# A change to a kernel

A Trainium2 kernel in Tile for eight cores. Each change is traced through the code before it is run; then its result is given, and at the end why.

## The inputs

From the reference program:

~~~python
D_MODEL = 1024
BATCH = 1
SEQ = 1024
DEPTH = 1
DEC_BATCH = 1
DEC_SEQ = 256
PAST_LEN = 128
D_PLE = 256
D_CONV = D_MODEL // 2
D_RWKV = D_MODEL // 2
HEAD_SIZE = 64
N_HEADS = D_RWKV // HEAD_SIZE
LORA_W = 64
LORA_A = 64
LORA_G = 128
D_FF = 11 * D_MODEL // 4
NORM_EPS = 1e-6
GN_EPS = HEAD_SIZE * 1e-5
IN_SIZES = (D_CONV, D_CONV, D_CONV, D_RWKV, D_RWKV, D_RWKV,
            LORA_W + LORA_A, LORA_W + LORA_A, LORA_G, D_MODEL, D_MODEL)
IN_COLS = sum(IN_SIZES)
kernel_name = 'hybrid_bidir_conv_rwkv7_encoder'
_drawn_inputs = setup_float32
def setup_float32(seed: int = 0) -> dict:
    key = jax.random.key(0)
    ks = iter(jax.random.split(key, 48))
    L = DEPTH
    def nrm(shape, scale):
        return scale * jax.random.normal(next(ks), shape, jnp.float32)
    def gain(shape):
        return 1.0 + nrm(shape, 0.05)
    return {
        'x_prompt': nrm((BATCH, SEQ, D_MODEL), 1.0),
        'x_sample': nrm((DEC_BATCH, DEC_SEQ, D_MODEL), 1.0),
        'p_prompt': nrm((DEPTH, BATCH, SEQ, D_PLE), 1.0),
        'p_sample': nrm((DEPTH, DEC_BATCH, DEC_SEQ, D_PLE), 1.0),
        'norm_mix_pre': gain((L, D_MODEL)),
        'norm_mix_post': gain((L, D_MODEL)),
        'norm_ffn_pre': gain((L, D_MODEL)),
        'norm_ffn_post': gain((L, D_MODEL)),
        'norm_ple_post': gain((L, D_MODEL)),
        'w_in': nrm((L, D_MODEL, IN_COLS), D_MODEL ** -0.5),
        'conv_w': nrm((L, 3, D_CONV), 3 ** -0.5),
        'conv_b': nrm((L, D_CONV), 0.02),
        'w_branch_a': nrm((L, D_CONV, D_MODEL), D_CONV ** -0.5),
        'shift_mu': jax.random.uniform(next(ks), (L, 2, LORA_W + LORA_A), jnp.float32, 0.2, 0.8),
        'decay_w0': -3.0 + nrm((L, 2, D_RWKV), 1.5),
        'decay_w2': nrm((L, 2, LORA_W, D_RWKV), 0.1),
        'iclr_a0': nrm((L, 2, D_RWKV), 0.5),
        'iclr_a2': nrm((L, 2, LORA_A, D_RWKV), LORA_A ** -0.5),
        'gate_g2': nrm((L, LORA_G, D_RWKV), LORA_G ** -0.5),
        'k_k': 0.85 + nrm((L, D_RWKV), 0.05),
        'k_a': 1.0 + nrm((L, D_RWKV), 0.05),
        'r_k': nrm((L, N_HEADS, HEAD_SIZE), 0.1),
        'gn_w': gain((L, D_RWKV)),
        'gn_b': nrm((L, D_RWKV), 0.02),
        'w_branch_b': nrm((L, D_RWKV, D_MODEL), D_RWKV ** -0.5),
        'w_out': nrm((L, D_MODEL, D_MODEL), D_MODEL ** -0.5),
        'w_up': nrm((L, D_MODEL, 2 * D_FF), D_MODEL ** -0.5),
        'ffn_conv_w': nrm((L, 3, 2 * D_FF), 3 ** -0.5),
        'ffn_conv_b': nrm((L, 2 * D_FF), 0.02),
        'w_down': nrm((L, D_FF, D_MODEL), D_FF ** -0.5),
        'w_ple': nrm((L, D_PLE, D_MODEL), D_PLE ** -0.5),
        'w_ple_gate': nrm((L, D_MODEL, D_MODEL), D_MODEL ** -0.5),
    }
def setup_float32(seed=0):
    import zlib
    import numpy as np
    out = dict(_drawn_inputs(seed))
    spreads = {}
    factors = {'conv_b': 4.466,
     'decay_w2': 3.699,
     'k_k': 3.633,
     'k_a': 3.395,
     'gn_w': 3.322,
     'gn_b': 8.0,
     'ffn_conv_b': 3.845}
    for name, (base, spread) in spreads.items():
        noise = np.random.default_rng([zlib.crc32(name.encode()), seed]).standard_normal(out[name].shape)
        drawn = base * np.exp(spread * noise) if base else spread * noise
        out[name] = __import__('jax').numpy.asarray(drawn.astype(out[name].dtype))
    for name, factor in factors.items():
        out[name] = (out[name] * factor).astype(out[name].dtype)
    return out
def setup_inputs():
    return {k: jnp.asarray(v).astype(jnp.bfloat16) for k, v in setup_float32(0).items()}
~~~

## The kernel

This version passes the check below. Parts that the changes do not touch are left out, as marked.

~~~python
import contextlib
import math
import ml_dtypes
import numpy as np
import concourse.bass as bass
from concourse import mybir
from concourse.replica_groups import CoreAddress, get_dma_mask_from_physical, logical_to_physical_core_id
BF = mybir.dt.bfloat16
F32 = mybir.dt.float32
I32 = mybir.dt.int32
ACT = mybir.ActivationFunctionType
ALU = mybir.AluOpType
AX = mybir.AxisListType
P = 128
KO = 8
CDEC = math.exp(-0.5)
UW = 1288
NL = 166
LH = 168
NF = 164
def input_shard_spec():
    h8 = ("core_a", "core_b", "hbm")
# ... lines 23 to 42 left out
    def put(name, a):
        nonlocal off
        a = np.asarray(a, dtype=np.float32).reshape(128, -1)
        cols[name] = (off, off + a.shape[1])
        parts.append(a)
        off += a.shape[1]
# ... lines 49 to 71 left out
def _mask_table():
    m = np.ones((8, 40, 1), dtype=np.float32)
    m[0, 0:2] = 0
    m[7, 2:4] = 0
    m[0, 4:6] = 0
    m[7, 38:40] = 0
    return m.reshape(8 * 40, 1).astype(ml_dtypes.bfloat16)
def kernel(tc, ins, outs):
    nc = tc.nc
    V, S, G, T, SY = nc.vector, nc.scalar, nc.gpsimd, nc.tensor, nc.sync
# ... lines 82 to 84 left out
    CW = ctab.shape[1]
    pid_s = nc.sync.partition_id()
    RG = [list(range(8))]
    def preload(name):
        tc.keep_in_program_order(S.preload_act_table_set(name))
    def tt(eng, out, a, b, op):
        return eng.tensor_tensor(out, a, b, op)
    with (
        tc.sbuf_pool(name="pers", bufs=1) as pp,
        tc.sbuf_pool(name="wts", bufs=1) as wp,
        tc.psum_pool(name="ps", bufs=1) as psp,
        contextlib.ExitStack() as ctx,
    ):
        cyc = [0]
        def psw(shape, dt=F32):
            return psp.tile(shape, dt, name="psw", tag="w", bufs=5)
        def psd(shape, dt=F32):
            return psp.tile(shape, dt, name="psd", tag="d", bufs=3)
        def psx(shape, dt=F32):
            cyc[0] += 1
            return psw(shape, dt) if cyc[0] % 8 < 5 else psd(shape, dt)
        ct = pp.tile([P, CW], BF, name="ct")
        def cc(name):
            a, b = ccol[name]
            return ct[:, a:b]
        ident = cc("ident")
        u_own = pp.tile([P, KO, LH], BF, name="u_own")
        yb = pp.tile([P, 4, NL], BF, name="yb", tag="yb")
        tg = pp.tile([P, 16, NL], BF, name="tg")
        ma = pp.tile([P, KO, NL], BF, name="ma")
        xe = pp.tile([P, KO, LH], BF, name="xe")
        xo = xe[:, :, 1:167]
        pT = pp.tile([P, 2, NF], BF, name="pT")
        vec = pp.tile([P, 58], F32, name="vec")
        fcv = pp.tile([P, 4, 44], F32, name="fcv")
        send = pp.tile([P, 8, NL], BF, name="send")
        recv = pp.tile([P, 8, NL], BF, name="recv")
        bcon = pp.tile([P, 4], F32, name="bcon")
        V.memset(bcon[:, 0:1], 1e-6)
        V.memset(bcon[:, 1:2], -0.5)
        V.memset(bcon[:, 2:3], 64e-5)
        G.memset(send[:], 0.0)
        WB = 5
        wq = []
        def wblk(src3, parts=P, pool=None, tag="wblk", bufs=WB, after=None, eng=None):
            t = (pool or wp).tile([P, 4096], BF, name="wblk", tag=tag, bufs=bufs)
            a, b = src3.shape[1], src3.shape[2]
            if after is not None:
                G.tensor_copy(t[0:1, 0:1], after) if eng is G else S.copy(t[0:1, 0:1], after)
            v = t[0:parts, 0:a * b].rearrange("p (a b) -> p a b", a=a)
            nc.sync.dma_start(out=v, in_=src3)
            return v
        w_in = ins["w_in"][0]
        def win_cols(c0, n):
            return w_in[:, c0:c0 + n].rearrange("(ko ki) n -> ki ko n", ki=P)
        kp_cm = tc.sbuf_pool(name="wkv", bufs=1, side="left")
        kp = kp_cm.__enter__()
        ka_cm = tc.sbuf_pool(name="wkva", bufs=1, side="right")
        ka = ka_cm.__enter__()
        if True:
            uT = kp.tile([P, KO, 1280], BF, name="uT", tag="U20")
            xab = kp.tile([P, 2, 1024], BF, name="xab", tag="X0")
            xa, xb = xab[:, 0, :], xab[0:40, 1, :]
            mk = ka.tile([40, 1], BF, name="mk")
            xpd, xsd = ins["x_prompt"][0], ins["x_sample"][0]
            nc.sync.dma_start(out=xa, in_=xpd[bass.ds(pid_s * 128, 128), :])
            nc.scalar.dma_start(out=ct[:, 0:2 * P], in_=cdram[:, 0:2 * P])
            nc.sync.dma_start(out=xb[0:2, :], in_=xpd[bass.ds((pid_s * 128 + 1022) % 1024, 2), :])
            nc.sync.dma_start(out=xb[2:4, :], in_=xpd[bass.ds((pid_s * 128 + 128) % 1024, 2), :])
            nc.sync.dma_start(out=xb[4:6, :], in_=xsd[bass.ds((pid_s * 32 + 254) % 256, 2), :])
            nc.sync.dma_start(out=xb[6:38, :], in_=xsd[bass.ds(pid_s * 32, 32), :])
            nc.sync.dma_start(out=xb[38:40, :], in_=xsd[bass.ds((pid_s * 32 + 32) % 256, 2), :])
            nc.sync.dma_start(out=mk[:], in_=mdram[bass.ds(pid_s * 40, 40), :])
            v1 = ka.tile([64, P], BF, name="v1")
            nc.scalar.dma_start(out=v1[0:8, :], in_=ins["norm_mix_pre"][0].rearrange("(r c) -> r c", c=P))
            nc.scalar.dma_start(out=v1[56:58, :], in_=ins["shift_mu"][0])
            wA = kp.tile([P, KO, 576], BF, name="wA", tag="W10")
            nc.scalar.dma_start(out=wA[:, :, 192:576], in_=win_cols(3072, 384))
            preload("natural_log_exp_and_others")
            xs = kp.tile([P, 10, 1024], BF, name="xs", tag="B20")
            for i in range(10):
                src = ins["x_prompt"][0, 128 * i:128 * (i + 1), :] if i < 8 else ins["x_sample"][0, 128 * (i - 8):128 * (i - 7), :]
                nc.sync.dma_start(out=xs[:, i, :], in_=src)
                if i == 1:
                    for q in range(3):
                        nc.sync.dma_start(
                            out=wA[:, :, 64 * q:64 * q + 64],
                            in_=w_in[:, bass.ds(pid_s * 64 + (1536 + 512 * q), 64)].rearrange("(ko ki) n -> ki ko n", ki=P),
                        )
            nc.sync.dma_start(out=ct[:, 2 * P:], in_=cdram[:, 2 * P:])
            for nm, r0, n in (("norm_mix_post", 8, 8), ("norm_ffn_pre", 16, 8),
                              ("norm_ffn_post", 24, 8), ("norm_ple_post", 32, 8), ("conv_b", 52, 4)):
                nc.gpsimd.dma_start(out=v1[r0:r0 + n, :], in_=ins[nm][0].rearrange("(r c) -> r c", c=P))
            nc.gpsimd.dma_start(out=v1[40:52, :], in_=ins["conv_w"][0].rearrange("t (r c) -> (t r) c", c=P))
            hb = kp.tile([P, 5, 64], BF, name="hb")
            for q, nm in enumerate(("k_k", "k_a", "r_k", "gn_w", "gn_b")):
                src = ins[nm][0:1, 0, :] if nm == "r_k" else ins[nm][0:1, :]
                nc.sync.dma_start(out=hb[:, q, :], in_=src.to_broadcast([P, 64]))
            wl2 = ka.tile([P, 2, P], BF, name="wl2")
            brow = ka.tile([P, 2, 2, 64], BF, name="brow")
            V.memset(wl2[:], 0.0)
            V.memset(brow[:], 0.0)
            nc.sync.dma_start(out=wl2[0:64, :, 0:64], in_=ins["decay_w2"][0].rearrange("d k n -> k d n"))
            nc.sync.dma_start(out=wl2[64:128, :, 64:128], in_=ins["iclr_a2"][0].rearrange("d k n -> k d n"))
            nc.sync.dma_start(out=brow[0:1, :, 0, :], in_=ins["decay_w0"][0:1, :, :])
            nc.sync.dma_start(out=brow[0:1, :, 1, :], in_=ins["iclr_a0"][0:1, :, :])
            g2 = ka.tile([P, 64], BF, name="g2")
            nc.sync.dma_start(out=g2[:], in_=ins["gate_g2"][0])
            v2 = ka.tile([44, 4, P], BF, name="v2")
            nc.sync.dma_start(out=v2[:, 0:3, :], in_=ins["ffn_conv_w"][0].rearrange("t (r c) -> r t c", c=P))
            nc.sync.dma_start(out=v2[:, 3, :], in_=ins["ffn_conv_b"][0].rearrange("(r c) -> r c", c=P))
            wz = ka.tile([P, 512], BF, name="wz")
            V.memset(wz[:], 0.0)
            pz = psd([P, 512])
            for _ in range(24):
                T.matmul(pz[:], wz[:, 0:P], wz[:], start=True, stop=True)
            pv = psd([P, 64], BF)
            T.transpose(pv[:, 0:58], v1[0:58, :], ident[0:58, 0:58])
            V.tensor_copy(vec[:], pv[:, 0:58])
            with tc.high_priority():
                V.tensor_scalar(xb, xb, mk[:, 0:1], None, ALU.mult)
            xgs = kp.tile([P, 2, KO, LH], BF, name="xgs", tag="X1")
            xg, sqo = xgs[:, 0], xgs[:, 1]
            gpre = vec[:, 0:8].unsqueeze(2)
            pt = psd([P, KO, P], BF)
            pt2 = psd([P, KO, 40], BF)
            for ko in range(KO):
                V.tensor_scalar(wA[:, ko, 192:576], wA[:, ko, 192:576], vec[:, ko:ko + 1], None, ALU.mult)
            omu = kp.tile([P, 2], F32, name="omu")
            V.tensor_scalar(omu[:], vec[:, 56:58], -1.0, 1.0, ALU.mult, ALU.add)
            with tc.high_priority():
                for ko in range(KO):
                    T.transpose(pt[:, ko, :], xa[:, ko * P:(ko + 1) * P], ident)
                for ko in range(KO):
                    T.transpose(pt2[:, ko, :], xb[:, ko * P:(ko + 1) * P], ident[0:40, 0:40])
                S.copy(xe[:, :, 2:130], pt[:])
                S.copy(xe[:, :, 130:168], pt2[:, :, 2:40])
                V.tensor_copy(xe[:, :, 0:2], pt2[:, :, 0:2])
            ps = psd([P, LH])
            zps = psd([P, 3, LH])
            with tc.high_priority():
                for h in range(2):
                    hs_ = slice(4 * h, 4 * h + 4)
                    tt(V, sqo[:, hs_, :], xe[:, hs_, :], xe[:, hs_, :], ALU.mult)
                for d in range(3):
                    for ko in range(KO):
                        T.matmul(zps[:, d, :], wA[:, ko, 192 + 128 * d:320 + 128 * d], xe[:, ko, :], start=ko == 0, stop=ko == KO - 1)
                    if d == 1:
                        for ko in range(KO):
                            T.matmul(ps[:], cc("ones"), sqo[:, ko, :], start=ko == 0, stop=ko == KO - 1)
            rso = ka.tile([P, LH], F32, name="rso")
            zn = ka.tile([P, 3, LH], F32, name="zn", tag="th", bufs=2)
            zs = ka.tile([P, 3, NF], BF, name="zs")
            zq = ka.tile([P, 2, NF], F32, name="zq", tag="th", bufs=2)
            with tc.high_priority():
                S.activation(rso[:], ps[:], ACT.Ln, bias=bcon[:, 0:1], scale=1.0 / 1024)
                S.activation(rso[:], rso[:], ACT.Exp, scale=-0.5)
                tt(V, zn[:], zps[:], rso[:].unsqueeze(1).to_broadcast([P, 3, LH]), ALU.mult)
                for d in range(2):
                    sh = 1 if d == 0 else 3
                    S.activation(zq[:, d, :], zn[:, d, 2:166], ACT.Copy, scale=omu[:, d:d + 1])
                    V.scalar_tensor_tensor(zs[:, d, :], zn[:, d, sh:sh + NF], vec[:, 56 + d:57 + d], zq[:, d, :], ALU.mult, ALU.add)
                S.activation(zs[0:64, 0:2, :], zs[0:64, 0:2, :], ACT.Tanh)
                S.activation(zs[:, 2, :], zn[:, 2, 2:166], ACT.Tanh, scale=0.5)
                V.tensor_scalar(zs[:, 2, :], zs[:, 2, :], 0.5, 0.5, ALU.mult, ALU.add)
            zr = ka.tile([P, 8, 3, NF], BF, name="zr")
            with tc.collective(replica_groups=RG, shared_outs=[zr[:]], sems=1) as cx:
                (zsem,) = cx.sems
                inc = cx.remote_dma_broadcast_einops(zr[:].rearrange("p r a f -> p r (a f)"), zs[:].rearrange("p a f -> p (a f)"), remote_sem=zsem, repeat="R p f -> S p R f")
                cx.wait_inc(zsem, inc, acquire=[zr[:]])
            wAs = wA
            for ko in range(KO):
                V.tensor_scalar(wA[:, ko, 0:192], wA[:, ko, 0:192], vec[:, ko:ko + 1], None, ALU.mult)
            ss = kp.tile([P, 10], F32, name="ss")
            rs = kp.tile([P, 10], F32, name="rs")
            rkv = kp.tile([P, 10, 3, 64], BF, name="rkv")
            r_ = rkv[:, :, 0, :]
            k_ = rkv[:, :, 1, :]
            v_ = rkv[:, :, 2, :]
            sig = ka.tile([P, 10, 2, 2, 64], BF, name="sig")
            kkr = ka.tile([P, 10, 64], BF, name="kkr")
            kka = ka.tile([P, 10, 64], BF, name="kka")
            k1 = ka.tile([P, 10, 64], BF, name="k1")
            sq = ka.tile([P, 10, 64], F32, name="sq", tag="sq")
            bv = kp.tile([P, 10, 64], BF, name="bv")
            s10 = ka.tile([P, 10], F32, name="s10")
            rk10 = ka.tile([P, 10], F32, name="rk10")
            b10 = kp.tile([P, 10], F32, name="b10")
            nb = ka.tile([P, 10, 2, 64], BF, name="nb")
            kd = ka.tile([P, 10, 2, 64], BF, name="kd")
            nkk = ka.tile([P, 10, 64], BF, name="nkk")
            asig = sig[:, :, :, 1, :]
            eR = kp.tile([P, 4, 10, 2, 64], BF, name="eR", tag="Z")
            PQKR = ka.tile([P, 4, 10, 2, 64], BF, name="PQKR")
            Q2 = kp.tile([P, 10, 2, 64], BF, name="Q2")
            K2 = kp.tile([P, 10, 2, 64], BF, name="K2")
            X = [kp.tile([P, 2, 10, P], BF, name=f"X{q}", tag=f"X{q}") for q in range(2)]
            TT = kp.tile([P, 10, 4, P], BF, name="TT", tag="W10")
            GM = kp.tile([P, 2, 10, 4, P], BF, name="GM", tag="B20")
            def hbc(q, a, b):
                return hb[:, q, :].unsqueeze(1).to_broadcast([P, b - a, 64])
            def p_rkv(i2s):
                pss = []
                for i2 in i2s:
                    for i in (2 * i2, 2 * i2 + 1):
                        junk = ka.tile([P, 1024], BF, name="junk", tag="junk", bufs=1)
                        S.activation(junk[:], xs[:, i, :], ACT.Square, accum_out=ss[:, i:i + 1])
                        pt = psw([P, KO, P], BF)
                        for ko in range(KO):
                            T.transpose(pt[:, ko, :], xs[:, i, ko * P:(ko + 1) * P], ident)
                        V.tensor_copy(uT[:, :, 128 * i:128 * i + P], pt[:])
                    ps = psw([P, 2, 192])
                    for h in range(2):
                        c0 = 128 * (2 * i2 + h)
                        for ko in range(KO):
                            T.matmul(ps[:, h, :], uT[:, ko, c0:c0 + P], wA[:, ko, 0:192], start=ko == 0, stop=ko == KO - 1)
                    pss.append(ps)
                a, b = 2 * i2s[0], 2 * i2s[-1] + 2
                ms2 = ka.tile([P, b - a], F32, name="ms2", tag="ms2", bufs=2)
                V.tensor_scalar(ms2[:], ss[:, a:b], 1.0 / 1024, 1e-6, ALU.mult, ALU.add)
                tt(G, rs[:, a:b], ms2[:], bcon[:, 1:2].to_broadcast([P, b - a]), ALU.pow)
                for i in range(a, b):
                    ro, ri = rkv[:, i, :, :].rearrange("p q n -> p (q n)"), pss[(i - a) // 2][:, i % 2, :]
                    if i % 2:
                        V.tensor_scalar(ro, ri, rs[:, i:i + 1], None, ALU.mult)
                    else:
                        S.activation(ro, ri, ACT.Copy, scale=rs[:, i:i + 1])
            def zl(i, d):
                if i < 8:
                    return zr[:, i, d, 0:128]
                return zsm[:, d, 4 * (i - 8):4 * (i - 7), :].rearrange("p a b -> p (a b)")
            def p_lora(i2s):
                for i2 in i2s:
                    ps = psw([P, 2, 2, 128]) if i2 < 2 else psd([P, 2, 2, 128])
                    for h in range(2):
                        for d in range(2):
                            T.matmul(ps[:, h, d, :], zl(2 * i2 + h, d), wl2[:, d, :], start=True, stop=False)
                            T.matmul(ps[:, h, d, :], cc("ones"), brow[:, d, :, :].rearrange("p a b -> p (a b)"), start=False, stop=True)
                    th = ka.tile([P, 512], F32, name="th", tag="th", bufs=2)
                    S.activation(th[:], ps[:].rearrange("p a b c -> p (a b c)"), ACT.Tanh, scale=0.5)
                    V.tensor_scalar(sig[:, 2 * i2:2 * i2 + 2].rearrange("p i d a n -> p (i d a n)"),
                                    th[:], 0.5, 0.5, ALU.mult, ALU.add)
            def p_kk(a, b):
                n = b - a
                kr = kkr[:, a:b, :]
                tt(V, kr, k_[:, a:b], hbc(0, a, b), ALU.mult)
                tt(V, sq[:, a:b, :], kr, kr, ALU.mult)
                V.tensor_reduce(s10[:, a:b], sq[:, a:b, :], AX.X, ALU.add)
                V.tensor_scalar(s10[:, a:b], s10[:, a:b], 1e-24, None, ALU.max)
                tt(G, rk10[:, a:b], s10[:, a:b], bcon[:, 1:2].to_broadcast([P, n]), ALU.pow)
                tt(V, kr, kr, rk10[:, a:b].unsqueeze(2).to_broadcast([P, n, 64]), ALU.mult)
                V.tensor_scalar(nkk[:, a:b, :], kr, -1.0, None, ALU.mult)
                tt(V, kka[:, a:b, :], k_[:, a:b], hbc(1, a, b), ALU.mult)
                tt(V, k1[:, a:b, :], k_[:, a:b], kka[:, a:b, :], ALU.subtract)
            def p_dec(a, b):
                for i0 in range(a, b, 4):
                    n = min(4, b - i0)
                    for q, (nm, sc) in enumerate((("tri_i", -CDEC), ("tri_x", -CDEC), ("tri_s", -CDEC))):
                        ps = psw([P, 4, 2, 64])
                        for d in range(2):
                            T.matmul(ps[:, 0:n, d, :], cc(nm + str(d)), sig[:, i0:i0 + n, d, 0, :], start=True, stop=True)
                        dst = eR[:, q, i0:i0 + n].rearrange("p i d n -> p (i d n)")
                        srcp = ps[:, 0:n].rearrange("p i d n -> p (i d n)")
                        S.activation(dst, srcp, ACT.Exp, scale=sc)
                        if q == 0:
                            S.activation(eR[:, 3, i0:i0 + n].rearrange("p i d n -> p (i d n)"), srcp, ACT.Exp, scale=CDEC)
            def p_prod(a, b):
                for d in range(2):
                    tt(V, nb[:, a:b, d, :], nkk[:, a:b], asig[:, a:b, d, :], ALU.mult)
                    tt(V, PQKR[:, 0, a:b, d, :], nb[:, a:b, d, :], eR[:, 3, a:b, d, :], ALU.mult)
                    tt(V, kd[:, a:b, d, :], kka[:, a:b], asig[:, a:b, d, :], ALU.mult)
                    tt(V, kd[:, a:b, d, :], kd[:, a:b, d, :], k1[:, a:b], ALU.add)
                    tt(V, PQKR[:, 1, a:b, d, :], kd[:, a:b, d, :], eR[:, 3, a:b, d, :], ALU.mult)
                    tt(V, PQKR[:, 2, a:b, d, :], kkr[:, a:b], eR[:, 1, a:b, d, :], ALU.mult)
                    tt(V, PQKR[:, 3, a:b, d, :], r_[:, a:b], eR[:, 0, a:b, d, :], ALU.mult)
            def p_tt(a, b):
                for c2 in range(a // 2, b // 2):
                    pt = psw([P, 2, 4, P], BF)
                    for h in range(2):
                        for q in range(4):
                            T.transpose(pt[:, h, q, :], PQKR[:, q, 2 * c2 + h].rearrange("p d n -> p (d n)"), ident)
                    if c2 % 2:
                        S.copy(TT[:, 2 * c2:2 * c2 + 2], pt[:])
                    else:
                        V.tensor_copy(TT[:, 2 * c2:2 * c2 + 2], pt[:])
            def p_gram(c):
                for d in range(2):
                    sl = slice(64 * d, 64 * d + 64)
                    ps = psw([P, 4, P])
                    rhs = TT[sl, c, 2:4, :].rearrange("p q t -> p (q t)")
                    T.matmul(ps[:, 0:2, :].rearrange("p q t -> p (q t)"), TT[sl, c, 0, :], rhs, start=True, stop=True)
                    T.matmul(ps[:, 2:4, :].rearrange("p q t -> p (q t)"), TT[sl, c, 1, :], rhs, start=True, stop=True)
                    gmo, pso = GM[:, d, c].rearrange("p q t -> p (q t)"), ps[:].rearrange("p q t -> p (q t)")
                    if c >= 4 and d == 1:
                        S.copy(gmo, pso)
                        tt(V, gmo, gmo, cc("mask1"), ALU.mult)
                    elif c >= 4:
                        tt(V, gmo, pso, cc("mask0"), ALU.mult)
                    elif (c + d) % 2 == 0:
                        tt(V, gmo, pso, cc("mask" + str(d)), ALU.mult)
                    else:
                        S.copy(gmo, pso)
                        tt(G, gmo, gmo, cc("mask" + str(d)), ALU.mult)
            p_rkv((0,))
            p_rkv((1,))
            p_rkv((2,))
            p_kk(0, 4)
            p_rkv((3,))
            p_rkv((4,))
            zsm = ka.tile([P, 3, 8, 32], BF, name="zsm")
            for d in range(3):
                S.copy(zsm[:, d, :, :], zr[:, :, d, 132:164])
            p_lora((0, 1, 2, 3, 4))
            p_dec(0, 4)
            p_kk(4, 10)
# ... lines 400 to 404 left out
            p_gram(1)
            p_gram(2)
            p_gram(3)
            p_tt(4, 10)
            for h in range(2):
                hs_ = slice(4 * h, 4 * h + 4)
                tt(G, xg[:, hs_, :], xe[:, hs_, :], gpre[:, hs_, :].to_broadcast([P, 4, LH]), ALU.mult)
                tt(V, u_own[:, hs_, :], xg[:, hs_, :], rso[:].unsqueeze(1).to_broadcast([P, 4, LH]), ALU.mult)
            pv2 = psd([P, 4, 64], BF)
            for q in range(4):
                T.transpose(pv2[:, q, 0:44], v2[:, q, :], ident[0:44, 0:44])
            V.tensor_copy(fcv[:], pv2[:, :, 0:44])
            pa_ = ka.tile([P, 256], BF, name="pa_")
            pb_ = ka.tile([32, 256], BF, name="pb_")
            nc.sync.dma_start(out=pa_[:], in_=ins["p_prompt"][0, 0])
            nc.sync.dma_start(out=pb_[:], in_=ins["p_sample"][0, 0])
            G.memset(pT[:], 0.0)
            pt = psd([P, 2, 160], BF)
            for q in range(2):
                T.transpose(pt[:, q, 0:128], pa_[:, q * P:(q + 1) * P], ident)
                T.transpose(pt[:, q, 128:160], pb_[:, q * P:(q + 1) * P], ident[0:32, 0:32])
            V.tensor_copy(pT[:, :, 0:128], pt[:, :, 0:128])
            V.tensor_copy(pT[:, :, 132:164], pt[:, :, 128:160])
            wg = [wblk(win_cols(3456 + 512 * q, 512), after=rkv[0:1, 4, 0, 0:1]) for q in range(4)]
            wc = [wblk(win_cols(512 * q, 512), after=rkv[0:1, 4, 0, 0:1] if q == 0 else None) for q in range(3)]
            wa = []
            def f_conv(j):
                ps = psd([P, 3, LH])
                for q in range(3):
                    for ko in range(KO):
                        T.matmul(ps[:, q, :], wc[q][:, ko, 128 * j:128 * j + 128], u_own[:, ko, :], start=ko == 0, stop=ko == KO - 1)
                hs = kp.tile([P, LH], F32, name="hs", tag="hs", bufs=2)
                cv = kp.tile([P, LH], F32, name="cv", tag="cv", bufs=2)
                tm = kp.tile([P, NL], F32, name="tm", tag="tm", bufs=2)
                S.copy(hs[:], ps[:, 0, :])
                tt(V, cv[:], ps[:, 2, :], hs[:], ALU.mult)
                S.activation(tm[:], cv[:, 1:167], ACT.Identity, bias=vec[:, 52 + j:53 + j], scale=vec[:, 44 + j:45 + j])
                V.scalar_tensor_tensor(tm[:], cv[:, 0:166], vec[:, 40 + j:41 + j], tm[:], ALU.mult, ALU.add)
                V.scalar_tensor_tensor(tm[:], cv[:, 2:168], vec[:, 48 + j:49 + j], tm[:], ALU.mult, ALU.add)
                tt(V, yb[:, j, :], ps[:, 1, 1:167], tm[:], ALU.mult)
            def f_gate(o0):
                no = min(3, 16 - o0)
                ps = psd([P, 3, NL])
                for o in range(o0, o0 + no):
                    for ko in range(KO):
                        T.matmul(ps[:, o - o0, :], wg[o // 4][:, ko, 128 * (o % 4):128 * (o % 4) + 128], u_own[:, ko, 1:167], start=ko == 0, stop=ko == KO - 1)
                S.activation(tg[:, o0:o0 + no, :], ps[:, 0:no, :], ACT.Tanh, scale=0.5)
            def f_ba(o0):
                if not wa:
                    wa.append(wblk(ins["w_branch_a"][0].rearrange("(ko ki) n -> ki ko n", ki=P)))
                no = min(3, 8 - o0)
                ps = psd([P, 3, NL])
                for o in range(o0, o0 + no):
                    for ko in range(4):
                        T.matmul(ps[:, o - o0, :], wa[0][:, ko, 128 * o:128 * o + 128], yb[:, ko, :], start=ko == 0, stop=ko == 3)
                V.scalar_tensor_tensor(ma[:, o0:o0 + no, :], tg[:, o0:o0 + no, :], 1.0, ps[:, 0:no, :], ALU.add, ALU.mult)
# ... lines 461 to 468 left out
            gt = kp.tile([P, 10, 64], BF, name="gt")
            for a, b in ((0, 8), (8, 10)):
                ps = psw([P, 8, 64])
                for i in range(a, b):
                    T.matmul(ps[:, i - a, :], zl(i, 2), g2[:], start=True, stop=True)
                S.copy(gt[:, a:b, :], ps[:, 0:b - a, :])
            rk = ka.tile([P, 10, 64], BF, name="rk", tag="junk", bufs=1)
            rkf = ka.tile([P, 10, 64], F32, name="rkf", tag="sq")
# ... lines 477 to 479 left out
            V.tensor_reduce(b10[:], rkf[:], AX.X, ALU.add)
            tt(G, bv[:], v_, b10[:].unsqueeze(2).to_broadcast([P, 10, 64]), ALU.mult)
            tt(G, bv[:], bv[:], hbc(4, 0, 10), ALU.add)
            tt(G, bv[:], bv[:], gt[:], ALU.mult)
            tt(G, gt[:], gt[:], hbc(3, 0, 10), ALU.mult)
            wmd = kp.tile([P, 10, 2], F32, name="wmd")
            ps = psw([P, 10, 2])
            def step_of(c, d):
                if d == 0:
                    return c
                return 7 - c if c < 8 else 17 - c
            for d in range(2):
                for c in range(10):
                    T.matmul(ps[64 * d:64 * d + 64, step_of(c, d), :], sig[:, c, d, 0, :], cc("ind" + str(d)), start=True, stop=True)
            S.activation(wmd[:], ps[:], ACT.Exp, scale=-CDEC)
            AA = kp.tile([P, 4, 2, 10, P], BF, name="AA", tag="U20")
            Ab = [AA[:, q] for q in range(2)]
            ATb = [AA[:, 2 + q] for q in range(2)]
            cgs = ((0, 4), (4, 4), (8, 2))
            for c0, n in cgs:
                for d in range(2):
                    ps = psw([P, 4, P], BF)
                    for c in range(c0, c0 + n):
                        T.transpose(ps[:, c - c0, :], GM[:, d, c, 0, :], ident)
                    if d == 0:
                        S.copy(Ab[0][:, d, c0:c0 + n, :], ps[:, 0:n, :])
# ... lines 506 to 513 left out
            ka_cm.__exit__(None, None, None)
            wup = ctx.enter_context(tc.sbuf_pool(name="wup", bufs=1, side="right", reuse_waits="tile"))
            for j in range(7):
                Xi, Xo = X[j % 2], X[(j + 1) % 2]
                Ai, Ao = Ab[j % 2], Ab[(j + 1) % 2]
                ATo = ATb[j % 2]
                def AT(d, c):
                    return GM[:, d, c, 0, :] if j == 0 else ATb[(j + 1) % 2][:, d, c, :]
# ... lines 522 to 546 left out
            XF = X[1]
            for f in fills[:-3]:
                f()
            zpo = kp.tile([P, 5, 640], F32, name="zpo", tag="Z")
# ... lines 551 to 555 left out
            Sst = kp.tile([P, 10, 64], BF, name="Sst")
            Sall = kp.tile([P, 10, 64], BF, name="Sall")
            def put_s(j):
                S.copy(Sall[0:64, j, :], Sst[0:64, j, :])
                G.tensor_copy(Sall[64:128, 7 - j if j < 8 else 8, :], Sst[64:128, j, :])
            yo = kp.tile([P, 10, 64], BF, name="yo", tag="X0")
            st6 = kp.tile([P, 10, 6], F32, name="st6")
            mv = kp.tile([P, 10, 2], F32, name="mv")
            rv = kp.tile([P, 10, 1], F32, name="rv")
            m2 = kp.tile([P, 10, 1], F32, name="m2")
# ... lines 566 to 597 left out
            def p_re(c0, n):
                ps = psw([P, 4, P])
                T.matmul(ps[:, 0:n, :], ident, TT[:, c0:c0 + n, 3, :], start=True, stop=False)
                for d in range(2):
                    for c in range(c0, c0 + n):
                        T.matmul(ps[64 * d:64 * d + 64, c - c0, :], XF[:, d, c, 0:64], GM[:, d, c, 1, :], start=False, stop=c == c0 + n - 1)
                S.copy(Re[:, c0:c0 + n, :], ps[:, 0:n, :])
            groups = ((0, 1, 6, 7), (8, 9), (2, 3, 4, 5))
            pout = []
            def p_out1(cs):
                ps = psw([P, 4, 64])
                pout.append(ps)
                for i, c in enumerate(cs):
                    o = ps[:, i, :]
                    T.matmul(o, GM[:, 0, c, 3, :], v_[:, c, :], start=i == 0, stop=False)
                    T.matmul(o, GM[:, 1, c, 3, :], v_[:, c, :], start=False, stop=False)
                    T.matmul(o, GM[:, 0, c, 1, :], XF[:, 0, c, 64:128], start=False, stop=False)
                    T.matmul(o, GM[:, 1, c, 1, :], XF[:, 1, c, 64:128], start=False, stop=False)
# ... lines 616 to 628 left out
                def grp(ap):
                    if cs[0] == 0:
                        return ap[:, 0:8, :].rearrange("p (x y) o -> p x y o", y=2)[:, 0::3]
                    return ap[:, cs[0]:cs[-1] + 1, :]
# ... lines 633 to 674 left out
        for q in range(5):
            t = wup.tile([P, 2, KO, 256], BF, name="wu", tag="wu", bufs=5)
# ... lines 677 to 680 left out
        with tc.collective(replica_groups=RG, shared_outs=[recv[:]], sems=1) as cx:
            (rsem,) = cx.sems
            inc = cx.remote_dma_broadcast_einops(recv[:], send[:], remote_sem=rsem, rearrange="R p S f -> S p R f")
            cx.wait_inc(rsem, inc, acquire=[recv[:]], expected_ns=3000)
        with tc.sbuf_pool(name="post", bufs=1, side="left", reuse_waits="tile") as fp:
            mg = fp.tile([P, KO, NL], BF, name="mg")
            recv2 = fp.tile([P, 4, NL], BF, name="recv2")
# ... lines 688 to 690 left out
            for q in range(5, 11):
                if q < 9:
                    if q % 2:
                        t2 = fp.tile([P, 2, 2, KO, 256], BF, name="wu2", tag="big", bufs=2)
# ... lines 695 to 697 left out
                else:
                    t = wup.tile([P, 2, KO, 256], BF, name="wu", tag="wu", bufs=5)
# ... lines 700 to 703 left out
            for o0 in range(0, 8, 3):
# ... lines 705 to 710 left out
                tt(V, mg[:, o0:o0 + no, :], mg[:, o0:o0 + no, :], ma[:, o0:o0 + no, :], ALU.add)
            def expn(out, in_, scale=1.0 / 1024):
                S.activation(out, in_, ACT.Ln, bias=bcon[0:out.shape[0], 0:1], scale=scale)
                S.activation(out, out, ACT.Exp, scale=-0.5)
            x1 = fp.tile([P, KO, NL], F32, name="x1")
            mm = fp.tile([P, KO, NL], F32, name="mm")
            sqs = fp.tile([P, 3, KO, NL], BF, name="sqs")
            sxx = fp.tile([P, NL], F32, name="sxx")
            u2 = fp.tile([P, KO, NL], BF, name="u2")
# ... lines 720 to 742 left out
            rr = fp.tile([P, NL], F32, name="rr")
            rr2 = fp.tile([P, NL], F32, name="rr2")
            t2 = fp.tile([P, NL], F32, name="t2")
# ... lines 746 to 760 left out
            def kq(q):
                return {}
            hid = fp.tile([P, 22, NF], BF, name="hid")
# ... lines 764 to 768 left out
            for j in range(22):
# ... lines 770 to 774 left out
                for g in range(2):
                    cj = 22 * g + j
                    t = fp.tile([P, NF], F32, name=f"h{g}", tag=f"h{g}", bufs=3)
# ... lines 778 to 781 left out
                ge = fp.tile([P, NF], F32, name="ge", tag="ge", bufs=3)
# ... lines 783 to 785 left out
            ev = fp.tile([P, 8, 1024], BF, name="ev", tag="big", bufs=2)
            evs = fp.tile([P, 8, 256], BF, name="evs", tag="big", bufs=2)
            s32 = fp.tile([P, P], F32, name="s32")
# ... lines 789 to 791 left out
            gpl = fp.tile([P, 1280], BF, name="gpl")
# ... lines 793 to 813 left out
            x2b = fp.tile([P, KO, P], BF, name="x2b")
            x2s = fp.tile([P, 2, 4, 32], BF, name="x2s")
# ... lines 816 to 822 left out
            pw = fp.tile([P, 1280], BF, name="pw")
# ... lines 824 to 841 left out
            tq = fp.tile([P, 1280], BF, name="tq")
            tu = fp.tile([P, 1280], BF, name="tu")
            fin = fp.tile([P, 1280], BF, name="fin")
            jk = fp.tile([P, 512], BF, name="jk")
            sa = fp.tile([P, 4], F32, name="sa")
            st = fp.tile([P, 2], F32, name="st")
            r3 = fp.tile([P, 2], F32, name="r3")
# ... lines 849 to 864 left out
            with tc.collective(replica_groups=RG, shared_outs=[ev[:], evs[:]], sems=5) as cx:
                def send(parts):
                    for arm in tc.SwitchCoreId([mybir.EngineType.Pool]):
# ... lines 868 to 873 left out
                        if rank == 0 and len(parts) > 1:
                            cx.wait_entry_barrier(synchronizes=[])
                        for sem, t, ds, fs in parts:
                            if rank == 0:
                                cx.wait_inc(sem, sum(m.bit_count() for m in masks[1:]), acquire=[t[:, 1:8, ds]])
                            else:
                                cx.remote_dma(t[:, rank, ds], fin[:, fs], remote_sem=sem, pid=dst.pnc, routing_id=dst.rid, dma_engine_mask=masks[rank])
# ... lines 881 to 908 left out
~~~

## The check

Each version is built for the chip and then run in the instruction-level simulator with its race detector on. The run must end, and the outputs must be finite and agree with the reference within bounds. A version can fail by a data race, a semaphore race, a deadlock, NaN or inf, wrong values, a read of memory that it has not written, or a refusal by the build. The simulator fills memory that was never written with NaN and refuses most reads of bytes that still belong to an earlier tile. Tile gives a tile its slot at its first write; tiles of one tag take their slots in the order in which the code first writes them, while other ready work may be reordered; a deadlock over slots is found when the kernel is built.

## Change 1, to the kernel above

~~~diff
--- before.py
+++ after.py
@@ -142,7 +142,7 @@
         ka_cm = tc.sbuf_pool(name="wkva", bufs=1, side="right")
         ka = ka_cm.__enter__()
         if True:
-            uT = kp.tile([P, KO, 1280], BF, name="uT", tag="U20")
+            uG = kp.tile([P, 8, KO, LH], BF, name="uG", tag="U20")
             xab = kp.tile([P, 2, 1024], BF, name="xab", tag="X0")
             xa, xb = xab[:, 0, :], xab[0:40, 1, :]
             mk = ka.tile([40, 1], BF, name="mk")
@@ -161,16 +161,11 @@
             wA = kp.tile([P, KO, 576], BF, name="wA", tag="W10")
             nc.scalar.dma_start(out=wA[:, :, 192:576], in_=win_cols(3072, 384))
             preload("natural_log_exp_and_others")
-            xs = kp.tile([P, 10, 1024], BF, name="xs", tag="B20")
-            for i in range(10):
-                src = ins["x_prompt"][0, 128 * i:128 * (i + 1), :] if i < 8 else ins["x_sample"][0, 128 * (i - 8):128 * (i - 7), :]
-                nc.sync.dma_start(out=xs[:, i, :], in_=src)
-                if i == 1:
-                    for q in range(3):
-                        nc.sync.dma_start(
-                            out=wA[:, :, 64 * q:64 * q + 64],
-                            in_=w_in[:, bass.ds(pid_s * 64 + (1536 + 512 * q), 64)].rearrange("(ko ki) n -> ki ko n", ki=P),
-                        )
+            for q in range(3):
+                nc.sync.dma_start(
+                    out=wA[:, :, 64 * q:64 * q + 64],
+                    in_=w_in[:, bass.ds(pid_s * 64 + (1536 + 512 * q), 64)].rearrange("(ko ki) n -> ki ko n", ki=P),
+                )
             nc.sync.dma_start(out=ct[:, 2 * P:], in_=cdram[:, 2 * P:])
             for nm, r0, n in (("norm_mix_post", 8, 8), ("norm_ffn_pre", 16, 8),
                               ("norm_ffn_post", 24, 8), ("norm_ple_post", 32, 8), ("conv_b", 52, 4)):
@@ -220,6 +215,20 @@
                 S.copy(xe[:, :, 2:130], pt[:])
                 S.copy(xe[:, :, 130:168], pt2[:, :, 2:40])
                 V.tensor_copy(xe[:, :, 0:2], pt2[:, :, 0:2])
+            with tc.collective(replica_groups=RG, shared_outs=[uG[:]], sems=1) as cx:
+                (usem,) = cx.sems
+                with tc.high_priority():
+                    inc = cx.remote_dma_broadcast_einops(uG[:].rearrange("p r a f -> p r (a f)"), xe[:].rearrange("p a f -> p (a f)"), remote_sem=usem, repeat="R p f -> S p R f")
+                cx.wait_inc(usem, inc, acquire=[uG[:]], expected_ns=7000)
+            sso = ka.tile([P, 2], F32, name="sso")
+            junk = ka.tile([P, 1024], BF, name="junk", tag="junk", bufs=1)
+            zsb = ka.tile([P, 3 * NF + 2], BF, name="zs")
+            S.activation(junk[:], xa, ACT.Square, accum_out=sso[:, 0:1])
+            V.tensor_scalar(sso[:, 1:2], sso[:, 0:1], 1.0 / 1024, 1e-6, ALU.mult, ALU.add)
+            tt(G, sso[:, 0:1], sso[:, 1:2], bcon[:, 1:2], ALU.pow)
+            zh, zl_ = zsb[:, 3 * NF:3 * NF + 1], zsb[:, 3 * NF + 1:3 * NF + 2]
+            V.tensor_copy(zh, sso[:, 0:1])
+            tt(V, zl_, sso[:, 0:1], zh, ALU.subtract)
             ps = psd([P, LH])
             zps = psd([P, 3, LH])
             with tc.high_priority():
@@ -234,7 +243,7 @@
                             T.matmul(ps[:], cc("ones"), sqo[:, ko, :], start=ko == 0, stop=ko == KO - 1)
             rso = ka.tile([P, LH], F32, name="rso")
             zn = ka.tile([P, 3, LH], F32, name="zn", tag="th", bufs=2)
-            zs = ka.tile([P, 3, NF], BF, name="zs")
+            zs = zsb[:, 0:3 * NF].rearrange("p (a f) -> p a f", a=3)
             zq = ka.tile([P, 2, NF], F32, name="zq", tag="th", bufs=2)
             with tc.high_priority():
                 S.activation(rso[:], ps[:], ACT.Ln, bias=bcon[:, 0:1], scale=1.0 / 1024)
@@ -247,16 +256,27 @@
                 S.activation(zs[0:64, 0:2, :], zs[0:64, 0:2, :], ACT.Tanh)
                 S.activation(zs[:, 2, :], zn[:, 2, 2:166], ACT.Tanh, scale=0.5)
                 V.tensor_scalar(zs[:, 2, :], zs[:, 2, :], 0.5, 0.5, ALU.mult, ALU.add)
-            zr = ka.tile([P, 8, 3, NF], BF, name="zr")
-            with tc.collective(replica_groups=RG, shared_outs=[zr[:]], sems=1) as cx:
+            zrb = ka.tile([P, 8, 3 * NF + 2], BF, name="zr")
+            zr = zrb[:, :, 0:3 * NF].rearrange("p r (a f) -> p r a f", a=3)
+            rsg = ka.tile([P, 8, 1], F32, name="rsg")
+            with tc.collective(replica_groups=RG, shared_outs=[zrb[:]], sems=1) as cx:
                 (zsem,) = cx.sems
-                inc = cx.remote_dma_broadcast_einops(zr[:].rearrange("p r a f -> p r (a f)"), zs[:].rearrange("p a f -> p (a f)"), remote_sem=zsem, repeat="R p f -> S p R f")
-                cx.wait_inc(zsem, inc, acquire=[zr[:]])
+                inc = cx.remote_dma_broadcast_einops(zrb[:], zsb[:], remote_sem=zsem, repeat="R p f -> S p R f")
+                cx.wait_inc(zsem, inc, acquire=[zrb[:]], expected_ns=1500)
             wAs = wA
             for ko in range(KO):
                 V.tensor_scalar(wA[:, ko, 0:192], wA[:, ko, 0:192], vec[:, ko:ko + 1], None, ALU.mult)
-            ss = kp.tile([P, 10], F32, name="ss")
-            rs = kp.tile([P, 10], F32, name="rs")
+            rss = kp.tile([P, 2, 2], F32, name="rss")
+            uS = kp.tile([P, 2, KO, P], BF, name="uS", tag="X0")
+            sqS = kp.tile([P, 2, KO, P], BF, name="sqS", tag="Z")
+            psS = psd([P, 2])
+            for h in range(2):
+                S.copy(uS[:, h].rearrange("p k (r t) -> p k r t", r=4), uG[:, 4 * h:4 * h + 4, :, 134:166].rearrange("p r k t -> p k r t"))
+                tt(V, sqS[:, h], uS[:, h], uS[:, h], ALU.mult)
+                for ko in range(KO):
+                    T.matmul(psS[:, h:h + 1], sqS[:, h, ko, :], cc("ones")[:, 0:1], start=ko == 0, stop=ko == KO - 1)
+            V.tensor_scalar(rss[:, 0, :], psS[:], 1.0 / 1024, 1e-6, ALU.mult, ALU.add)
+            tt(G, rss[:, 1, :], rss[:, 0, :], bcon[:, 1:2].to_broadcast([P, 2]), ALU.pow)
             rkv = kp.tile([P, 10, 3, 64], BF, name="rkv")
             r_ = rkv[:, :, 0, :]
             k_ = rkv[:, :, 1, :]
@@ -281,41 +301,31 @@
             X = [kp.tile([P, 2, 10, P], BF, name=f"X{q}", tag=f"X{q}") for q in range(2)]
             TT = kp.tile([P, 10, 4, P], BF, name="TT", tag="W10")
             GM = kp.tile([P, 2, 10, 4, P], BF, name="GM", tag="B20")
+            tt(V, rsg[:], zrb[:, :, 3 * NF:3 * NF + 1], zrb[:, :, 3 * NF + 1:3 * NF + 2], ALU.add)
             def hbc(q, a, b):
                 return hb[:, q, :].unsqueeze(1).to_broadcast([P, b - a, 64])
-            def p_rkv(i2s):
-                pss = []
-                for i2 in i2s:
-                    for i in (2 * i2, 2 * i2 + 1):
-                        junk = ka.tile([P, 1024], BF, name="junk", tag="junk", bufs=1)
-                        S.activation(junk[:], xs[:, i, :], ACT.Square, accum_out=ss[:, i:i + 1])
-                        pt = psw([P, KO, P], BF)
-                        for ko in range(KO):
-                            T.transpose(pt[:, ko, :], xs[:, i, ko * P:(ko + 1) * P], ident)
-                        V.tensor_copy(uT[:, :, 128 * i:128 * i + P], pt[:])
-                    ps = psw([P, 2, 192])
-                    for h in range(2):
-                        c0 = 128 * (2 * i2 + h)
-                        for ko in range(KO):
-                            T.matmul(ps[:, h, :], uT[:, ko, c0:c0 + P], wA[:, ko, 0:192], start=ko == 0, stop=ko == KO - 1)
-                    pss.append(ps)
-                a, b = 2 * i2s[0], 2 * i2s[-1] + 2
-                ms2 = ka.tile([P, b - a], F32, name="ms2", tag="ms2", bufs=2)
-                V.tensor_scalar(ms2[:], ss[:, a:b], 1.0 / 1024, 1e-6, ALU.mult, ALU.add)
-                tt(G, rs[:, a:b], ms2[:], bcon[:, 1:2].to_broadcast([P, b - a]), ALU.pow)
-                for i in range(a, b):
-                    ro, ri = rkv[:, i, :, :].rearrange("p q n -> p (q n)"), pss[(i - a) // 2][:, i % 2, :]
+            def p_rkv(i2):
+                ps = psw([P, 2, 192])
+                for h in range(2):
+                    i = 2 * i2 + h
+                    for ko in range(KO):
+                        lhs = uG[:, i, ko, 2:130] if i < 8 else uS[:, i - 8, ko, :]
+                        T.matmul(ps[:, h, :], lhs, wA[:, ko, 0:192], start=ko == 0, stop=ko == KO - 1)
+                for h in range(2):
+                    i = 2 * i2 + h
+                    ro = rkv[:, i, :, :].rearrange("p q n -> p (q n)")
+                    sc = rsg[:, i, :] if i < 8 else rss[:, 1, i - 8:i - 7]
                     if i % 2:
-                        V.tensor_scalar(ro, ri, rs[:, i:i + 1], None, ALU.mult)
+                        V.tensor_scalar(ro, ps[:, h, :], sc, None, ALU.mult)
                     else:
-                        S.activation(ro, ri, ACT.Copy, scale=rs[:, i:i + 1])
+                        S.activation(ro, ps[:, h, :], ACT.Copy, scale=sc)
             def zl(i, d):
                 if i < 8:
                     return zr[:, i, d, 0:128]
                 return zsm[:, d, 4 * (i - 8):4 * (i - 7), :].rearrange("p a b -> p (a b)")
             def p_lora(i2s):
                 for i2 in i2s:
-                    ps = psw([P, 2, 2, 128]) if i2 < 2 else psd([P, 2, 2, 128])
+                    ps = psd([P, 2, 2, 128])
                     for h in range(2):
                         for d in range(2):
                             T.matmul(ps[:, h, d, :], zl(2 * i2 + h, d), wl2[:, d, :], start=True, stop=False)
@@ -385,12 +395,12 @@
                     else:
                         S.copy(gmo, pso)
                         tt(G, gmo, gmo, cc("mask" + str(d)), ALU.mult)
-            p_rkv((0,))
-            p_rkv((1,))
-            p_rkv((2,))
+            p_rkv(0)
+            p_rkv(1)
             p_kk(0, 4)
-            p_rkv((3,))
-            p_rkv((4,))
+            p_rkv(2)
+            p_rkv(3)
+            p_rkv(4)
             zsm = ka.tile([P, 3, 8, 32], BF, name="zsm")
             for d in range(3):
                 S.copy(zsm[:, d, :, :], zr[:, :, d, 132:164])
@@ -408,7 +418,7 @@
             p_tt(4, 10)
             for h in range(2):
                 hs_ = slice(4 * h, 4 * h + 4)
-                tt(G, xg[:, hs_, :], xe[:, hs_, :], gpre[:, hs_, :].to_broadcast([P, 4, LH]), ALU.mult)
+                tt(V, xg[:, hs_, :], xe[:, hs_, :], gpre[:, hs_, :].to_broadcast([P, 4, LH]), ALU.mult)
                 tt(V, u_own[:, hs_, :], xg[:, hs_, :], rso[:].unsqueeze(1).to_broadcast([P, 4, LH]), ALU.mult)
             pv2 = psd([P, 4, 64], BF)
             for q in range(4):
@@ -425,7 +435,7 @@
                 T.transpose(pt[:, q, 128:160], pb_[:, q * P:(q + 1) * P], ident[0:32, 0:32])
             V.tensor_copy(pT[:, :, 0:128], pt[:, :, 0:128])
             V.tensor_copy(pT[:, :, 132:164], pt[:, :, 128:160])
-            wg = [wblk(win_cols(3456 + 512 * q, 512), after=rkv[0:1, 4, 0, 0:1]) for q in range(4)]
+            wg = [wblk(win_cols(3456 + 512 * q, 512), after=rkv[0:1, 4, 0, 0:1] if q else None) for q in range(4)]
             wc = [wblk(win_cols(512 * q, 512), after=rkv[0:1, 4, 0, 0:1] if q == 0 else None) for q in range(3)]
             wa = []
             def f_conv(j):
~~~

### Trace

1. The hunks in order.
 - `uT` (tag U20) becomes `uG` `[P, 8, KO, LH]` in the same tag.
 - `xs` (tag B20) and its ten loads go; the three `wA` column loads remain.
 - A collective broadcasts `xe` into every core's `uG` on `usem`. `sso`, `junk` and `zsb` are added, with two extra columns `zh`, `zl_`.
 - `zs` becomes a view of `zsb`; `zr` a view of `zrb` `[P, 8, 494]`; `rsg` is added.
 - `ss`, `rs` go; `rss`, `uS` (tag X0), `sqS` (tag Z), `psS` (PSUM tag d) arrive.
 - `p_rkv` reads `uG`/`uS` and scales by `rsg`/`rss`; `p_lora` uses tag d only; the calls are reordered.
 - `xg` moves from Pool to Vector; `wg[0]` loses its `after`.

2. Sent bytes: is `xe` wholly written before the broadcast? Three copies write columns 2:130, 130:168 and 0:2, in all 128 partitions and all 8 `ko`. That is 0 to 167 complete. The send reads 8·168 = 1344 elements per partition, and `uG` holds 8 such rows. No printed line rewrites `xe`. The source is complete and stable.

3. Which tokens land where? `xe` column 2+t is own prompt token t, from `xa`. `pt2[:, :, 2:40]` goes to column 130, so `xb` row 6 lands at 134, and rows 6 to 37 (own samples) occupy 134:166. `p_rkv` takes `uG[:, i, ko, 2:130]`: trip i=0 is rank 0's prompt block, i=3 rank 3's, i=7 rank 7's. For h=1, `uS` takes ranks 4 to 7 at 134:166, giving token 128 + 32·r + t. The old loop used this order (`xs` rows 8 and 9). `zr` uses 132:164 because it drops two columns, so 134 agrees. Masked halo columns are not read. The copy has three free dims, k, r, t (source steps 168, 1344, 1), inside the row; the four-dimensional operand has room.

4. Are the scales on the right partition? `accum_out=sso[:, 0:1]` sums squares of `xa`, token t on partition t; mean, epsilon and the power -0.5 follow. `rkv` also has the token on its partition. `zh` is the bf16 rounding and `zl_` the residual; `rsg` adds them in F32, leaving roughly 16 bits. Column r of `rsg` is rank r, used as `rsg[:, i, :]`. For samples, `psS[:, h]` is lhsT `sqS` `[128, 128]` times one column of `ones`, token on partition. The passing `ps` uses the same table with scale 1/1024, so each entry acts as 1. `wA[:, ko, 0:192]` still receives the `vec` gain. The product matches x·rs·g·W.

5. Is every `zsb` element written before its send? `zs` spans 0:492 through d=0,1 (`scalar_tensor_tensor`) and d=2 (Tanh); `zh` is 492 and `zl_` 493. All 494 are covered. Both writes come before the send in code, so dependencies order them. `zrb` has 8 rows of 494, matching source and pattern. `rsg` is written before the first `p_rkv` call, from columns acquired by `cx.wait_inc(zsem, inc, acquire=[zrb[:]]...)`. No unwritten byte is read.

6. Can `usem` and `zsem` mix, or wait in a ring? Each collective takes its own semaphore. Every core sends `xe` before it needs `uG`, and `xe` depends on local loads only. If Pool holds the `usem` wait, the `sso` power behind it waits for peers' first sends, which need no `zsb`. No cycle between cores appears. The entry barrier before peers write into `uG` is issued inside `tc.collective`, whose body is not printed; `uG` is declared in `shared_outs`, as `recv` is.

7. SBUF tag order. X0: `xab`, `uS`, `X[0]`, `yo`. The last `xab` readers are the transposes and the Square, neither needing `uS`. Z: `sqS`, `eR`, `zpo`; `sqS` ends with the `psS` matmuls, and `eR` is first written in `p_dec`. U20: `uG`, then `AA`, written after all `p_rkv` reads. W10 and B20: `wA` ends in `p_rkv`, and `GM` now has no predecessor. Junk: `junk`, then `rk`. Does any release depend on the tag's next tile? None does.

8. PSUM slots. Tag d first writes run `pz`, `pv`, `pt`, `pt2`, `zps`, `ps`, `psS`, then five lora tiles over 3 buffers. `psS` can take `pt2`'s old slot, released after its copies, and frees on `rss[:, 0, :]`. Lora tiles free on their Tanh. Tag w: five `p_rkv` tiles fill exactly 5 slots while waiting for `rsg` and `rss`; neither needs tag w. No cycle.

9. Does the second `start` in `psS` spoil the first sum? The Trainium skill's PSUM page says it clears written-bits across the bank, not data. Group h=0 has finished its eight matmuls and h=1 writes another column, so column 0 stands. Vector reads after both, and Tile serializes same-bank engine pairs.

10. Operand legality. Pool's new powers use `sso`, `rss`, `bcon`, all SBUF. Vector takes one PSUM tensor in `rss[:, 0, :]`; the other scales are F32 `[P, 1]` SBUF pointers. `xg` on Vector has both inputs starting at partition 0. The Vector, Pool, Vector chain through `sso` receives Tile's semaphores. `wg[0]` without `after` only starts its load earlier.

11. Space. U20 grows from 20480 to 21504. On the left, `ss`, `rs` (64 each padded) give way to `rss` (32): net +928. On the right, `sso` and `rsg` add 64, `zrb` 32, and `ms2` removes 64: +32. Growth is 960 bytes. Does it fit? A sum needs CW and any unprinted left-pool tiles. Printed tiles, with CW taken near 2050, come to about 25792 pers + 40960 wts + 94976 left + 50112 right = 211840. The SBUF page of the Trainium skill gives about 208 KiB usable. Only about 1,000 would remain, before any unprinted tiles. An untagged 2560-byte `Re` would put even the version before the change over, and that version passes, so `Re` is no such tile, or this sum or the limit is off. The total cannot be formed, and a refusal for space remains open.

12. Leftover names: no printed line after the hunks reads `uT`, `xs`, `ss` or `rs`, and `zl_` does not shadow `zl`. Unprinted lines cannot be checked.

13. Weighing. No certain fault was found. The open risk is 960 bytes against an unformable total. The riskiest new access is the Tensor read of remotely written `uG`, closed by `cx.wait_inc(usem, inc, acquire=[uG[:]], expected_ns=7000)`. A pass is forecast, with space refusal the chief alternative.

Verdict before the run: it passes the check (chance of passing: 77 in 100).

### Result

The version passed the check.

## Why change 1 passed

A near version produced NaN or inf:

~~~text
concourse.bass_interp.WorkerFailure: Worker process crashed during simulation: 3 (exit code 1), 6 (exit code 1)
Worker 3 raised bass_rust.NonfiniteError: zs_243 has 1 nan elements, 0.0015814777327935222%
(The other workers' errors are in this exception's `raised`, and on stderr.)
~~~

From that version to this one:

~~~diff
--- before.py
+++ after.py
@@ -226,5 +226,8 @@
             S.activation(junk[:], xa, ACT.Square, accum_out=sso[:, 0:1])
             V.tensor_scalar(sso[:, 1:2], sso[:, 0:1], 1.0 / 1024, 1e-6, ALU.mult, ALU.add)
-            tt(G, zsb[:, 3 * NF:3 * NF + 2].bitcast(F32), sso[:, 1:2], bcon[:, 1:2], ALU.pow)
+            tt(G, sso[:, 0:1], sso[:, 1:2], bcon[:, 1:2], ALU.pow)
+            zh, zl_ = zsb[:, 3 * NF:3 * NF + 1], zsb[:, 3 * NF + 1:3 * NF + 2]
+            V.tensor_copy(zh, sso[:, 0:1])
+            tt(V, zl_, sso[:, 0:1], zh, ALU.subtract)
             ps = psd([P, LH])
             zps = psd([P, 3, LH])
@@ -256,5 +259,5 @@
             zrb = ka.tile([P, 8, 3 * NF + 2], BF, name="zr")
             zr = zrb[:, :, 0:3 * NF].rearrange("p r (a f) -> p r a f", a=3)
-            rsg = zrb[:, :, 3 * NF:3 * NF + 2].bitcast(F32)
+            rsg = ka.tile([P, 8, 1], F32, name="rsg")
             with tc.collective(replica_groups=RG, shared_outs=[zrb[:]], sems=1) as cx:
                 (zsem,) = cx.sems
@@ -299,4 +302,5 @@
             TT = kp.tile([P, 10, 4, P], BF, name="TT", tag="W10")
             GM = kp.tile([P, 2, 10, 4, P], BF, name="GM", tag="B20")
+            tt(V, rsg[:], zrb[:, :, 3 * NF:3 * NF + 1], zrb[:, :, 3 * NF + 1:3 * NF + 2], ALU.add)
             def hbc(q, a, b):
                 return hb[:, q, :].unsqueeze(1).to_broadcast([P, b - a, 64])
~~~

The easiest place to break was the inverse norm sent with the bf16 LoRA tile `zsb`. Its last two columns carry an F32 value, and the collective sends the whole tile as BF.

`V.tensor_copy(zh, sso[:, 0:1])` and `tt(V, zl_, sso[:, 0:1], zh, ALU.subtract)` keep it right. `zh` is the bf16 rounding and `zl_` the residual, so both are ordinary finite bf16 numbers. `tt(V, rsg[:], ...)` adds them back in F32.

The near version wrote the power through `zsb[:, 3 * NF:3 * NF + 2].bitcast(F32)`. The high half of a finite F32 read as bf16 is finite, but the low half is mantissa bits, and those can spell a NaN. The message fits: "zs_243 has 1 nan elements, 0.0015814777327935222%". `zsb` has 128 × 494 = 63232 elements, and 1/63232 is that percentage. So the check covered the whole tile as bf16 and found one bad pattern. The other 492 columns are written by the same lines in both versions and were finite in the run that passed, so the pattern sits in the last two columns, and there only the low half can be a NaN. Workers 3 and 6 crashed, which suits data-dependent bits.

The deciding rule: the source of a broadcast like this one is tested as it is read, in the dtype of the view through which it is read, and the send reads `zsb[:]` with no bitcast, so as bf16. Whether the near version would harm a chip is not run.

The gathered `uG` reads are held by `cx.wait_inc(usem, inc, acquire=[uG[:]], expected_ns=7000)`, which holds this core's later reads for the count.

The trace in hindsight. The forecast was right. Steps 4 and 5 decided the real risk: "`zh` is the bf16 rounding and `zl_` the residual", with all 494 columns written. They never asked why the F32 value was split, nor what its raw halves would be as bf16, so the reason is only partly reached.

The totals of step 11 recount to 960 and 211840.

Step 6 rested on the unprinted `tc.collective` body; `wait_inc` itself holds no engine by default. Step 11 rested on a guessed CW and an unprinted `Re`; step 12 on left-out lines. The result settles the space and leftover-name doubts, and, for the simulator only, the entry-barrier doubt.

To carry over. When an F32 value is packed into a bf16 tile that is sent or read as bf16, check that each half is itself a finite bf16 number: a rounding plus a residual is, while the raw low half of a bitcast may be a NaN pattern.
